# A change to a kernel

A Trainium2 kernel in raw Bass. Each change is traced through the code before it is run; then its result is given, and at the end why.

## The inputs

From the reference program:

~~~python
D_MODEL = 1024
BATCH = 1
SEQ = 256
DEPTH = 2
GRID_W = 64
CTX_LEN = 256
EPS = 1e-6
ROPE_THETA = 10000.0
Q_BLOCK = 128
FOURIER_WIDTH = D_MODEL // 4
FOURIER_GROUPS = 4
FOURIER_GROUP_DIM = FOURIER_WIDTH // FOURIER_GROUPS
DIFF_WIDTH = D_MODEL - FOURIER_WIDTH
DIFF_HEAD_DIM = 64
DIFF_V_DIM = 2 * DIFF_HEAD_DIM
DIFF_HEADS = DIFF_WIDTH // DIFF_V_DIM
IN_WIDTH_EVEN = 3 * DIFF_WIDTH + FOURIER_WIDTH
ATTN_SCALE = DIFF_HEAD_DIM ** -0.5
LAMBDA_STD = 0.1
CONV_WIDTH = 31
D_FF = -(-8 * D_MODEL // (3 * 256)) * 256
N_A_LAYERS = DEPTH // 2
N_B_LAYERS = DEPTH - N_A_LAYERS
D_RNN = D_MODEL
RG_HEADS = 4
RG_BLOCK = D_RNN // RG_HEADS
CONV_W = 4
RG_C = 8.0
HEAD_DIM = 128
N_HEADS = D_MODEL // HEAD_DIM
D_ATT = N_HEADS * HEAD_DIM
MOBA_BLOCK = 256
MOBA_TOPK = 3
Q_CHUNK = 16
NEG_INF = -1e30
_drawn_inputs = setup_inputs
def setup_inputs(seed=0):
    out = dict(first_inputs(seed))
    for name, value in second_inputs(seed + 1).items():
        if name != "x":
            out[name + "_2"] = value
    return out
def setup_inputs(seed=0):
    import zlib
    import numpy as np
    out = dict(_drawn_inputs(seed))
    spreads = {}
    factors = {'ev_lambda_q2': 8.0,
     'od_pw1_b': 8.0,
     'od_dw_b': 6.042,
     'od_ln_g': 3.55,
     'od_ln_b': 7.726,
     'od_pw2_b': 5.187,
     'norm_g_2': 5.685,
     'rg_conv_b_2': 7.574,
     'rg_b_a_2': 8.0,
     'rg_b_x_2': 8.0,
     'kv_norm_g_2': 8.0,
     'kv_mod_b_2': 8.0,
     'final_norm_g_2': 2.795}
    for name, (base, spread) in spreads.items():
        noise = np.random.default_rng([zlib.crc32(name.encode()), seed]).standard_normal(out[name].shape)
        drawn = base * np.exp(spread * noise) if base else spread * noise
        out[name] = jnp.asarray(drawn.astype(out[name].dtype))
    for name, factor in factors.items():
        out[name] = (out[name] * factor).astype(out[name].dtype)
    return out
~~~

## The kernel

This version passes the check below. Parts that the changes do not touch are left out, as marked.

~~~python
from contextlib import ExitStack
import concourse.bass as bass
from concourse import mybir
F32 = mybir.dt.float32
R32 = mybir.dt.float32r
BF16 = mybir.dt.bfloat16
ALU = mybir.AluOpType
ACT = mybir.ActivationFunctionType
AX_X = mybir.AxisListType.X
P = 128
D = 1024
KT = D // P
S = 256
NT = S // P
EPS = 1e-6
D_FF = 2816
DIFF_W = 768
HEADS = DIFF_W // P
# ... lines 19 to 59 left out
WHOLE = {"ss": NT, "ms": 1, "rstd": 1, "xn": NT, "tr": 2 * KT, "full": KT, "hi": KT, "lo": KT}
SPLIT = {"full": KT, "hi": KT, "lo": KT}
TILED = {"ss": 2 * NT, "ms": NT, "rstd": NT, "xn": NT, "tr": NT * KT, "full": NT * KT, "hi": NT * KT, "lo": NT * KT}
RESCALED = {"ss": 2 * NT, "ms": NT, "rstd": NT, "xn": NT}
GATED = {"diag": 1, "gmm": 1, "gate": 2}
PRODUCT = {**GATED, "part": 2}
STEPS = [("n_x", WHOLE), ("n_ctx", WHOLE),
         ("sub", {"ss": 12, "ms": 1, "rstd": 1, "xn": NT, "tr": 2 * HEADS, "full": HEADS, "hi": HEADS, "lo": HEADS}),
# ... lines 68 to 70 left out
         ("n_rg", {**TILED, "ss": NT}), ("rg", SPLIT), ("rg_out", PRODUCT), ("n_kv", TILED), ("n_att", {"tr": 2 * KT, **SPLIT}),
         ("ao", {"tr": 2 * KT, "hi": KT, "lo": KT}), ("att_out", PRODUCT), ("n_last", RESCALED), ("last", GATED)]
# ... lines 73 to 76 left out
        STEPS_BEFORE[_kind, _stage] = _seen.get(_kind, 0)
        _seen[_kind] = _seen.get(_kind, 0) + _count
ADDS = dict(STEPS)
AFTER_DENSE = ((4, 5), (2, 3))
AFTER_FFN = ((2, 4), (3, 5))
# ... lines 82 to 87 stand in the diff
    with ExitStack() as ctx:
        sems = {}
        def sem(name):
            if name not in sems:
                sems[name] = ctx.enter_context(nc.semaphore(name))
            return sems[name]
        def seen(kind, stage, n):
            return sem(kind), STEPS_BEFORE[kind, stage] + n
        ARENA = 16512
        def place(name, shape, offset, dtype=F32):
            return nc.alloc_sbuf_tensor_at(name, shape, dtype, offset=ARENA + offset)
        KB = 1024
# ... lines 100 to 104 left out
        BIG = 116 * KB
        xT_hi = place("xT_hi", [P, KT, S], 164 * KB, R32)
        xT_lo = place("xT_lo", [P, KT, S], 172 * KB, R32)
        x = place("x", [P, NT, D], 180 * KB)
        S1 = 188 * KB
        xn = place("xn", [P, NT, D], S1)
# ... lines 111 to 121 left out
        ident = small("ident", [P, P])
# ... lines 123 to 132 left out
        ss = small("ss", [P, 12])
# ... lines 134 to 140 left out
        rsum = small("rsum", [P, 2, 2])
# ... lines 142 to 151 left out
        ctxT_hi = place("ctxT_hi", [P, KT, S], BIG + 32 * KB, R32)
        ctxT_lo = place("ctxT_lo", [P, KT, S], BIG + 40 * KB, R32)
        qT = place("qT", [P, HEADS, S], BIG)
        kT = place("kT", [P, HEADS, KEYS], BIG + 6 * KB)
        v_tok = place("v_tok", [P, 4, DIFF_W], BIG + 18 * KB)
        f_tok = place("f_tok", [P, NT, S], BIG + 30 * KB)
        rope_cos = place("rope_cos", [P, 512], 196 * KB)
        rope_sin = place("rope_sin", [P, 512], 198 * KB)
        rot = place("rot", [P, 2, 512], S1)
        k_ctx = place("k_ctx", [P, 2, 512], S1 + 4 * KB)
        prob = place("prob", [P, 2, 2, 512], BIG + 32 * KB)
        diff = place("diff", [P, 2, 512], BIG + 40 * KB)
        diffT = place("diffT", [P, 2, 4, P], BIG + 44 * KB)
# ... lines 165 to 171 stand in the diff
        silu_g = place("silu_g", [P, NT, 256], BIG)
        hid = place("hid", [P, NT, 256], BIG + 2 * KB)
        hT_hi = place("hT_hi", [P, 2, S], BIG + 4 * KB, R32)
        hT_lo = place("hT_lo", [P, 2, S], BIG + 6 * KB, R32)
        zeros = place("zeros", [P, 512], BIG + 8 * KB, BF16)
# ... lines 177 to 194 left out
        y_full = place("y_full", [P, KT, S], S1)
# ... lines 196 to 208 left out
        bank = [ctx.enter_context(nc.psum_tensor(f"bank{i}", [P, 512], F32)) for i in range(8)]
# ... lines 210 to 212 left out
        s_hi, s_lo, s_used = sem("w_hi"), sem("w_lo"), sem("w_used")
        s_step, s_red, s_cols = sem("job_step"), sem("job_reduced"), sem("job_cols")
# ... lines 215 to 222 left out
        def _(sp):
# ... lines 224 to 299 left out
            for t in range(NT):
                sp.wait_ge(sem("result"), t + 1)
                sp.dma_start(out[0, t * P:(t + 1) * P, :], xn[:, t, :]).then_inc(sem("stored"), 16)
            sp.wait_ge(sem("stored"), 16 * NT)
        @block.gpsimd
        def _(pool):
# ... lines 306 to 331 left out
                    pool.wait_ge(sem("rot"), 16)
# ... lines 333 to 335 left out
            pool.wait_ge(sem("rot"), 16)
# ... lines 337 to 354 left out
            for n in range(2 * NT):
                t, cols = n // 2, slice(512 * (n % 2), 512 * (n % 2) + 512)
                pool.tensor_tensor(x[:, t, cols], x[:, t, cols], bias_gate[:, cols], ALU.add).then_inc(sem("x_bias"), 1)
# ... lines 358 to 387 left out
        def _(act):
            def split_hi(u, i=None):
                if u >= UNITS:
                    return
                n = u + ADA0
                act.wait_ge(landed[n % N_LAND], at(32 * (n // N_LAND + 1), i, 32))
                if u >= N_SPLIT:
                    act.wait_ge(s_used, at(u - N_SPLIT + 1, i, 6))
                act.activation(w_hi[u % N_SPLIT][:, :], w_land[n % N_LAND][:, :], ACT.Copy).then_inc(s_hi, 1)
            def norm_square(stage, src, junk):
                for t in range(NT):
                    act.activation(junk[:, t, :], src[:, t, :], ACT.Square,
                                   accum_out=ss[:, t:t + 1]).then_inc(sem("ss"), 1)
            def half_squares(stage, residual_steps, ns=range(2 * NT), tiles_first=False):
                for n in ns:
                    t, c = (n // 2, n % 2) if tiles_first else (n % 2, n // 2)
                    act.wait_ge(sem("xres"), residual_steps + n + 1)
                    if n >= 2:
                        act.wait_ge(*seen("ss", stage, n - 1))
                    act.activation(sq_half[:, n % 2, :], x[:, t, 512 * c:512 * c + 512], ACT.Square,
                                   accum_out=ss[:, 2 * t + c:2 * t + c + 1]).then_inc(sem("ss"), 1)
            def full_hi(stage, full, hi, ks=range(KT)):
                for n, k in enumerate(ks):
                    act.wait_ge(*seen("full", stage, n + 1))
                    act.activation(hi[:, k, :], full[:, k, :], ACT.Copy).then_inc(sem("hi"), 1)
            def tile_hi(stage, full, hi, unit, residual_steps=None):
                for n in range(NT * KT):
# ... lines 415 to 420 left out
                    act.activation(hi[:, k, t * P:t * P + P], full[:, k, t * P:t * P + P], ACT.Copy).then_inc(sem("hi"), 1)
            def gate_copy(stage, dst=None, b=4):
                dst = gate if dst is None else dst
                act.wait_ge(*seen("gmm", stage, 1))
                for h in range(2):
                    act.activation(dst[:, 512 * h:512 * h + 512], bank[b + h][:, :], ACT.Copy).then_inc(sem("gate"), 1)
# ... lines 427 to 450 left out
            act.dma_start(ident[:, :], t_in["k_ident"]).then_inc(sem("ident_in"), 16)
# ... lines 452 to 462 left out
            norm_square("n_x", x, xn)
# ... lines 464 to 471 left out
            act.activation(ada_rows[:, 0, :], bank[0][:, :], ACT.Copy).then_inc(sem("ada0_rows"), 1)
            act.wait_ge(sem("ada0_used"), ADA0)
            act.activation(ada_rows[:, 1, :], bank[1][:, :], ACT.Copy).then_inc(sem("ada0_rows"), 1)
            split_hi(0)
            split_hi(1)
            full_hi("n_x", xfull, xT_hi)
            turned = [0]
            def turn_copy(dst, h0, nh, tok):
                n = turned[0]
# ... lines 481 to 487 stand in the diff
                    for t in range(NT):
                        turn_copy(qT, 4 * c, 4 - 2 * c, t * P)
                if c in (2, 3):
                    for src in range(2):
                        for t in range(NT):
                            turn_copy(kT, 4 * (c - 2), 4 - 2 * (c - 2), (S if src == 0 else 0) + t * P)
            for c in range(5):
                if c == 2:
# ... lines 496 to 498 left out
                    act.activation(sp_c[:, 1, :], sp_c[:, 0, :], ACT.Exp, scale=-1.0).then_inc(sem("sp_exp"), 1)
                split_hi(2 * c + 2)
# ... lines 501 to 504 left out
                if c == 1:
                    act.wait_ge(sem("four_gmm"), 1)
                    act.activation(four_g[:, :, :, :].rearrange("p c f n -> p (c f n)"), bank[2][:, :], ACT.Copy).then_inc(sem("four_gs"), 1)
                    full_hi("n_ctx", ctx_full, ctxT_hi)
                if c < 2:
                    split_hi(2 * c + 3)
                if c == 1:
# ... lines 512 to 518 stand in the diff
                    for t in range(NT):
                        act.activation(k_ctx[:, t, :], bank[2 + t][:, :], ACT.Copy).then_inc(sem("in_act"), 1)
                if c == 3:
                    act.wait_ge(s_used, 8)
                    act.wait_ge(sem("turn"), 8)
# ... lines 524 to 537 stand in the diff
                    act.wait_ge(sem("d_nb"), n + 1)
                    if n >= 2:
                        act.wait_ge(sem("d_diff"), n - 1)
                    act.activation(prob[:, n % 2, c, :], bank[2 * (n % 2) + c][:, :], ACT.Exp, scale=0.125,
                                   bias=nb[:, n % 2, c:c + 1], accum_out=esum[:, n % 2, c:c + 1]).then_inc(sem("d_exp"), 1)
# ... lines 543 to 565 stand in the diff
                gate_copy(stage)
                if stage == "pw2":
                    gate_copy("pw2b", bias_gate, 6)
                if stage == "att_out":
                    gate_copy("last", last_gate, 6)
                split_hi(BASE[stage] + 4)
                half_squares(after, residual_steps, (0, 1, 2))
                split_hi(BASE[stage] + 5)
# ... lines 574 to 576 left out
            def ffn(layer, loops):
                base = BASE[f"ffn{layer}"]
                off = layer * FCH
                tile_hi(f"n_ffn{layer}", xfull, xT_hi, base + 2, 8 * layer)
                def silu(c, u, i=None):
                    act.wait_ge(s_used, at(u + 2, i, 6))
                    for t in range(NT):
                        act.activation(silu_g[:, t, :], bank[t][:, 0:256], ACT.Silu).then_inc(sem("silu_g"), 1)
                def hidden_hi(c, i=None):
                    act.wait_ge(sem("h_turn"), at(off + c + 1, i, 2))
                    act.activation(hT_hi[:, :, :].rearrange("p k s -> p (k s)"), bank[6][:, :], ACT.Copy).then_inc(sem("hT_hi"), 1)
                silu(0, base)
                split_hi(base + 3)
# ... lines 590 to 610 left out
            def rows_out(stage, dst, chunks):
                for c in chunks:
# ... lines 613 to 615 left out
                    act.wait_ge(s_used, BASE[stage] + 2 * c + 2)
                    if c >= 1:
                        act.wait_ge(sem(f"{stage}_turn"), c)
                    for t in range(NT):
                        act.activation(dst[:, t, :], bank[2 * (c % 2) + t][:, :], ACT.Copy).then_inc(sem(f"{stage}_tok"), 1)
                    yield c
            tile_hi("n_pw1", xfull, xT_hi, BASE["pw1"] + 2, 4)
            for c in rows_out("pw1", ag_tok, range(4)):
# ... lines 624 to 631 left out
                for e in range(2):
                    for n in range(PE_TAPS):
                        w = COL["od_dw_w_a"] + (CONV - PE_TAPS + n) * KT + 2 * c + e
                        act.activation(tap_diag[e][:, n, :], ident[:, :], ACT.Copy, scale=pcol[:, w:w + 1]).then_inc(sem("tap_diag"), 1)
            for k in range(KT):
                act.wait_ge(sem("ln_xc"), k + 1)
                act.activation(csq[:, k, :], conv[:, k, :], ACT.Square).then_inc(sem("ln_sq"), 1)
            for k in range(KT):
# ... lines 640 to 643 left out
                act.activation(xT_hi[:, k, :], xfull[:, k, :], ACT.Copy).then_inc(sem("hi"), 1)
            dense_out("pw2", "n_ffn1", 8)
            ffn(1, (3, 2))
            act.wait_ge(*seen("ss", "n_final", 2 * NT))
            for t in range(NT):
                act.wait_ge(sem("x_final"), t + 1)
                if t == 1:
                    act.wait_ge(*seen("ss", "n_rg", 1))
                act.activation(sq_half[:, :, :].rearrange("p c n -> p (c n)"), x[:, t, :], ACT.Square,
                               accum_out=ss[:, t:t + 1]).then_inc(sem("ss"), 1)
            tile_hi("n_rg", xfull, xT_hi, BASE["rg_in"] + 2)
            base = BASE["rg_in"]
            def rg_rows(c):
                act.wait_ge(s_used, base + 2 * c + 2)
                if c >= 1:
                    act.wait_ge(sem("rg_in_turn"), c)
                for t in range(NT):
                    act.activation(rg_tok[:, t, :], bank[2 * (c % 2) + t][:, :], ACT.Copy).then_inc(sem("rg_in_tok"), 1)
# ... lines 662 to 667 left out
            def rg_sigmoids(g):
# ... lines 669 to 675 left out
                if n == 0:
                    act.wait_ge(sem("rg_conv"), RG_CONV * 4 * (h // 2 + 1))
                    for k in (2 * h, 2 * h + 1):
                        act.wait_ge(sem("rg_sig"), rg_sigs(0, k))
                        act.activation(b_seq[:, k, :], r_gate[:, k, :], ACT.Tanh, scale=sp_c[:, 7, k:k + 1]).then_inc(sem("rg_th"), 1)
# ... lines 681 to 699 left out
            for k in range(KT):
                act.wait_ge(sem("rg_th"), k + 1)
                act.activation(r_gate[:, k, :], r_gate[:, k, :], ACT.Exp, scale=sp_c[:, 7, k:k + 1]).then_inc(sem("rg_a"), 1)
# ... lines 703 to 782 left out
                act.activation(xT_hi[:, k, :], bank[4 + k // 2][:, 256 * (k % 2):256 * (k % 2) + 256], ACT.Copy).then_inc(sem("hi"), 1)
# ... lines 784 to 786 left out
        def _(dve):
# ... lines 788 to 792 left out
            def split_lo(u, i=None):
                if u >= UNITS:
                    return
                n = u + ADA0
                dve.wait_ge(s_hi, at(u + 1, i, 6))
                dve.tensor_tensor(w_lo[u % N_SPLIT][:, :], w_land[n % N_LAND][:, :],
                                  w_hi[u % N_SPLIT][:, :].bitcast(F32), ALU.subtract).then_inc(s_lo, 1)
            def job_units(q, units, i=None):
                c = 0 if JOBS[q] < V_MOD0 else 2
                for j in units:
                    dve.wait_ge(a_landed[j % 2], at(16 * (2 * q + j // 2 + 1), i, 32))
                    for e in range(2):
                        n = 2 * j + e
                        w = a_land[j % 2][:, e * D:e * D + D]
                        if n == 0:
                            if q >= 1:
                                dve.wait_ge(s_red, at(q, i, 1))
                            ins = dve.tensor_scalar(job_sum[:, :], w, silu_c[:, c, n:n + 1], None, ALU.mult)
                        else:
                            dve.wait_ge(s_step, at(8 * q + n, i, 8))
                            ins = dve.scalar_tensor_tensor(out=job_sum[:, :], in0=w, scalar=silu_c[:, c, n:n + 1],
                                                           in1=job_sum[:, :], op0=ALU.mult, op1=ALU.add)
                        ins.then_inc(s_step, 1)
            def job_cols(q, i=None):
                v = JOBS[q]
                dve.wait_ge(s_red, at(q + 1, i, 1))
                if i is None:
                    dst, bias = mcol[:, v * KT:v * KT + KT], pcol[:, v * KT + (32 if v >= V_MOD0 else 0):][:, 0:KT]
                else:
                    dst = mcol[:, bass.ds(i * KT + v * KT, KT)]
                    bias = pcol[:, bass.ds(i * KT + (v * KT + (32 if v >= V_MOD0 else 0)), KT)]
                dve.tensor_tensor(dst, COLS[:, 0:KT], bias, ALU.add).then_inc(s_cols, 1)
# ... lines 825 to 830 left out
                        dve.tensor_scalar(dst[:, t, :], src[:, t, :], rstd[:, t:t + 1], None, ALU.mult).then_inc(sem("xn"), 1)
# ... lines 832 to 839 left out
                                      ALU.subtract).then_inc(sem("lo"), 1)
# ... lines 841 to 864 left out
            def tile_mean(stage, t, squares):
# ... lines 866 to 869 left out
                else:
                    link(dve.tensor_tensor(mean_sq, ss[:, 2 * t:2 * t + 1], ss[:, 2 * t + 1:2 * t + 2], ALU.add))
                    dve.tensor_scalar(mean_sq, mean_sq, 1.0 / D, EPS, ALU.mult, ALU.add).then_inc(sem("ms"), 1)
            def tile_normed(stage, t):
                dve.wait_ge(*seen("rstd", stage, t + 1))
                dve.tensor_scalar(xn[:, t, :], x[:, t, :], rstd[:, t:t + 1], None, ALU.mult).then_inc(sem("xn"), 1)
            def tile_operand(stage, full, hi, lo, shift, banks, between, unit, squares=2 * NT):
                def low(n):
                    t, k = n // KT, n % KT
                    cols = slice(t * P, t * P + P)
                    dve.wait_ge(*seen("hi", stage, n + 1))
                    dve.tensor_tensor(lo[:, k, cols], full[:, k, cols], hi[:, k, cols].bitcast(F32),
                                      ALU.subtract).then_inc(sem("lo"), 1)
                for n in range(NT * KT):
# ... lines 884 to 893 left out
                    if n % 4 == 0:
                        dve.wait_ge(*seen("tr", stage, n + 4))
                    dve.tensor_scalar(full[:, k, t * P:t * P + P], bank[banks[t][k // 4]][:, P * (k % 4):P * (k % 4) + P],
                                      a_col[:, k:k + 1], mc(shift, k, 1), ALU.mult, ALU.add).then_inc(sem("full"), 1)
# ... lines 898 to 906 left out
            dve.tensor_tensor(ada_sel[:, :].rearrange("p (h c) -> p h c", h=2), by_group[:, 0, :, 0:2], by_group[:, 1, :, 0:2],
                              ALU.add).then_inc(sem("ada_sel"), 1)
# ... lines 909 to 915 left out
            for n, dst in enumerate((mcol[:, 0:2 * KT], mcol_ctx[:, :])):
                dve.tensor_tensor(dst.rearrange("p (v h b) -> p v h b", v=2, h=2), turned[:, :, :, :, n], bias0,
                                  ALU.add).then_inc(sem("ada0_cols"), 1)
# ... lines 919 to 925 left out
            def lambda_dots():
# ... lines 927 to 929 left out
                for n in range(2):
                    dve.tensor_tensor_reduce(lam_junk[:, n, :], lam_in[:, 2 * n, :], lam_in[:, 2 * n + 1, :], 1.0, 0.0,
                                             ALU.mult, ALU.add, lam_tmp[:, n:n + 1]).then_inc(sem("lam_dot"), 1)
# ... lines 933 to 935 left out
                dve.scalar_tensor_tensor(out=sp_c[:, 0, :], in0=sp_c[:, 2, :], scalar=2.0, in1=lam,
                                         op0=ALU.mult, op1=ALU.add).then_inc(sem("sp_abs"), 1)
# ... lines 938 to 954 left out
            ITS = [(h, t) for h in range(HEADS) for t in range(NT)]
            def row_max(n):
                b = n % 2
                if n >= 2:
                    dve.wait_ge(sem("d_exp"), 2 * (n - 1))
# ... lines 960 to 965 left out
            def rotate(src, t, n):
# ... lines 967 to 976 left out
                dve.tensor_tensor(o4[:, :, 0, :], c4[:, :, 0, :], s4[:, :, 1, :], ALU.subtract).then_inc(sem("rot"), 1)
                dve.tensor_tensor(o4[:, :, 1, :], s4[:, :, 0, :], c4[:, :, 1, :], ALU.add).then_inc(sem("rot"), 1)
            plan = [((s_used, 2), 0, 512, 0), ((s_used, 4), 2, 256, 2), ((sem("in_lat"), 1), 0, 512, 4),
                    ((sem("in_lat"), 2), 0, 256, 8)]
            def take(c):
# ... lines 982 to 985 left out
                for t in range(NT):
                    if c or t:
                        dve.wait_ge(sem("rot"), 4 * c + 2 * t)
                    rotate(bank[b + t], t, n)
                    if c == 1:
                        dve.tensor_copy(f_tok[:, t, :], bank[b + t][:, 256:512]).then_inc(sem("f_tok"), 1)
                    if c == 3:
                        dve.tensor_copy(v_tok[:, NT + t, 0:256], bank[b + t][:, 256:512]).then_inc(sem("v_lat"), 1)
            split_lo(2)
            norm_stats("n_ctx", ctx_x, ctx_x)
            split_lo(3)
            lambda_dots()
            take(0)
            split_lo(4)
            full_lo("n_ctx", ctx_full, ctxT_hi, ctxT_lo, bank[4:8], lambda k: b_col[:, k:k + 1],
                    lambda k: mcol_ctx[:, k:k + 1], whole=True)
            split_lo(5)
            take(1)
            job_units(0, range(1))
            split_lo(6)
            take(2)
            job_units(0, (1,))
            split_lo(7)
            job_units(0, (2,))
            split_lo(8)
# ... lines 1011 to 1040 stand in the diff
                    row_max(n + 1)
                dve.wait_ge(sem("d_exp"), 2 * n + 2)
                if n >= 2:
                    dve.wait_ge(sem("d_o"), n - 1)
                link(dve.reciprocal(rsum[:, b, :], esum[:, b, :]))
                link(dve.tensor_scalar(rsum[:, b, 1:2], rsum[:, b, 1:2], esum[:, b, 0:1], lam_tmp[:, 5:6], ALU.mult, ALU.mult))
                if n >= 2:
# ... lines 1048 to 1057 stand in the diff
                dve.tensor_tensor(o, o, rstd[:, t * HEADS:t * HEADS + HEADS].unsqueeze(2).broadcast_to([P, HEADS, P]),
# ... lines 1059 to 1064 stand in the diff
                split_lo(BASE[stage] + 3)
                if stage == "out":
                    job_units(3, (0, 1))
                if stage == "pw2":
                    job_units(9, (2, 3))
# ... lines 1070 to 1073 left out
                residual(0, 1, 1, (s_used, BASE[stage] + 2))
                split_lo(BASE[stage] + 4)
                if stage == "out":
                    job_units(3, (2,))
# ... lines 1078 to 1080 left out
                split_lo(BASE[stage] + 5)
                return [(1, 1, 3, (s_used, BASE[stage] + 4))]
            mod_cols(pc("ffn_norm_g", 0, KT), 4)
            left = dense_residual("out", "n_ffn0")
            def ffn(layer, loops, first_job, left):
                base = BASE[f"ffn{layer}"]
                off = layer * FCH
                tile_operand(f"n_ffn{layer}", xfull, xT_hi, xT_lo, 6 * layer + 3, AFTER_DENSE, left, base + 2)
# ... lines 1089 to 1092 left out
                def hidden_lo(c, i=None):
                    dve.wait_ge(sem("hT_hi"), at(off + c + 1, i, 2))
                    dve.tensor_tensor(hT_lo[:, :, :].rearrange("p k s -> p (k s)"), bank[6][:, :],
                                      hT_hi[:, :, :].rearrange("p k s -> p (k s)").bitcast(F32),
                                      ALU.subtract).then_inc(sem("hT_lo"), 1)
# ... lines 1098 to 1103 left out
                dve.wait_ge(s_cols, first_job)
# ... lines 1105 to 1165 left out
            def conv_whole(c):
                dve.wait_ge(sem("conv_pe"), c + 1)
                for k in (2 * c, 2 * c + 1):
                    dve.wait_ge(sem("conv"), last_step[k])
                    dve.tensor_tensor(conv[:, k, :], conv[:, k, :], bank[6][:, 256 * (k % 2):256 * (k % 2) + 256],
                                      ALU.add).then_inc(sem("conv_whole"), 1)
# ... lines 1172 to 1185 left out
            for k in range(KT):
                dve.wait_ge(sem("conv_whole"), k + 1)
                dve.tensor_tensor(conv[:, k, :], conv[:, k, :], mean[:, :], ALU.subtract).then_inc(sem("ln_xc"), 1)
# ... lines 1189 to 1191 left out
            dve.tensor_scalar(ms[:, 0:NT], bank[4][:, 0:S].rearrange("p (t s) -> p t s", t=NT)[:, :, 0], 1.0 / D, EPS,
                              ALU.mult, ALU.add).then_inc(sem("ms"), 1)
            dve.wait_ge(*seen("rstd", "ln", 1))
            for t in range(NT):
                dve.tensor_scalar(rln[:, t * P:t * P + P], ident[:, :], rstd[:, t:t + 1], None, ALU.mult).then_inc(sem("ln_diag"), 1)
# ... lines 1197 to 1200 left out
            for k in range(KT):
                dve.wait_ge(*seen("hi", "ln", k + 1))
                dve.tensor_tensor(xT_lo[:, k, :], xfull[:, k, :], xT_hi[:, k, :].bitcast(F32),
                                  ALU.subtract).then_inc(sem("lo"), 1)
# ... lines 1205 to 1270 left out
            def rg_low(k):
                dve.wait_ge(*seen("hi", "rg", k + 1))
                dve.tensor_tensor(xT_lo[:, k, :], y_full[:, k, :], xT_hi[:, k, :].bitcast(F32),
                                  ALU.subtract).then_inc(sem("lo"), 1)
# ... lines 1275 to 1286 left out
            for stage in ("kv", "att_in"):
                if stage == "att_in":
                    job_cols(16)
                    dve.wait_ge(s_cols, 17)
                    mod_cols(pc("norm_g_2", KT, KT), V_MOD1 + 1)
                    dve.wait_ge(s_used, BASE["att_in"])
# ... lines 1293 to 1340 left out
            for k in range(KT):
                dve.wait_ge(*seen("hi", "ao", k + 1))
                dve.tensor_tensor(xT_lo[:, k, :], bank[4 + k // 2][:, 256 * (k % 2):256 * (k % 2) + 256],
                                  xT_hi[:, k, :].bitcast(F32), ALU.subtract).then_inc(sem("lo"), 1)
# ... lines 1345 to 1350 left out
            for t in range(NT):
                if t == 1:
                    tile_normed("n_last", 1)
                dve.wait_ge(*seen("xn", "n_last", t + 1))
                dve.tensor_tensor(xn[:, t, :], xn[:, t, :], last_gate[:, :], ALU.mult).then_inc(sem("result"), 1)
        @block.tensor
        def _(pe):
# ... lines 1358 to 1361 left out
            def unit_wait(u, i=None):
                pe.wait_ge(s_lo, at(u + 1, i, 6))
            def half(u, j, hi, lo, banks, last=None, ready=None, ts=range(NT), ks=range(4), part=False):
                wh = w_hi[u % N_SPLIT][:, :].rearrange("p (k n) -> p k n", k=4)
                wl = w_lo[u % N_SPLIT][:, :].rearrange("p (k n) -> p k n", k=4)
                for t in ts:
                    for k in ks:
                        if ready is not None and ADDS[ready]["lo"] == NT * KT:
                            pe.wait_ge(*seen("lo", ready, KT * t + 4 * j + k + 1))
                        elif ready is not None and t == 0:
                            pe.wait_ge(*seen("lo", ready, min(4 * j + k + 1, ADDS[ready]["lo"])))
                        kt = 4 * j + k
                        ins = three(banks[t][:, :], hi[:, kt, t * P:t * P + P], lo[:, kt, t * P:t * P + P],
                                    wh[:, k, :], wl[:, k, :], kt == 0, kt == KT - 1)
                    if part and j == 1 and t == 0:
                        ins.then_inc(sem("part"), 1)
                if last is not None:
                    ins.then_inc(last, 1)
                return ins
            def turn_norm(stage, src, banks):
                pe.wait_ge(*seen("xn", stage, NT))
                for k in range(KT):
                    for t in range(NT):
                        pe.transpose(banks[k // 2][:, 256 * (k % 2) + t * P:256 * (k % 2) + t * P + P],
                                     src[:, t, k * P:k * P + P], ident[:, :]).then_inc(sem("tr"), 1)
            def turn_tile(stage, t, banks):
                pe.wait_ge(*seen("xn", stage, t + 1))
                for k in range(KT):
                    pe.transpose(bank[banks[t][k // 4]][:, P * (k % 4):P * (k % 4) + P],
                                 xn[:, t, k * P:k * P + P], ident[:, :]).then_inc(sem("tr"), 1)
            def first_chunk(stage, u, banks, turned=False):
                if not turned:
                    turn_tile(stage, 0, banks)
                for j in range(2):
                    unit_wait(u + j)
                    half(u + j, j, xT_hi, xT_lo, bank[0:2], None, stage, (0,))
                turn_tile(stage, 1, banks)
                for j in range(2):
                    half(u + j, j, xT_hi, xT_lo, bank[0:2], s_used, stage, (1,))
            def gate_mm(stage, src=None, b=4):
                src = gate if src is None else src
                pe.wait_ge(*seen("diag", stage, 1))
                for h in range(2):
                    ins = pe.matmul(bank[b + h][:, :], ones[:, :], src[:, 512 * h:512 * h + 512], start=True, stop=True)
                ins.then_inc(sem("gmm"), 1)
# ... lines 1407 to 1412 stand in the diff
                        gate_mm("last", last_gate, 6)
                return mid
            def job_reduce(q, i=None):
                pe.wait_ge(s_step, at(8 * q + 8, i, 8))
                if q >= 1:
                    pe.wait_ge(s_cols, at(q, i, 1))
                for k in range(KT):
                    ins = pe.matmul(COLS[:, k:k + 1], job_sum[:, k * P:k * P + P], ones[:, 0:1], start=True, stop=True)
                ins.then_inc(s_red, 1)
            pe.wait_ge(sem("ident_in"), 16)
            pe.wait_ge(sem("ones"), 2)
            def turn_rows(g, dst):
                pe.wait_ge(sem(f"prow{g}"), 16 * len(ROW_GROUPS[g]))
                n = sum(k for _, k in ROW_GROUPS[g])
                pe.transpose(dst[:, 0:n], prow[0:n, g, :], ident[0:n, 0:n]).then_inc(sem("prow_tr"), 1)
# ... lines 1428 to 1433 left out
            for n in range(ADA0):
# ... lines 1435 to 1442 left out
                if n == 5:
                    turn_rows(1, bank[5])
                    pe.wait_ge(sem("cols_in"), 2)
                    turn_norm("n_x", xn, bank[4:8])
# ... lines 1447 to 1451 left out
            def turn_heads(c):
                nh = 4 if c % 2 == 0 else 2
                rot_need = {0: 4, 1: 8, 2: 12, 3: 16}[c]
                for src in range(1 if c < 2 else 2):
                    for t in range(NT):
                        n = turned[0]
                        turned[0] += 1
                        if src == 0:
                            pe.wait_ge(sem("rot"), rot_need - 2 * (1 - t))
                        else:
                            pe.wait_ge(sem("in_act"), {2: t + 1, 3: 2 + 2 * t + 1}[c])
                        if n >= 2:
# ... lines 1464 to 1476 stand in the diff
                    for j in range(2):
                        u = 2 * c + j
                        if side == 0:
                            unit_wait(u)
                        hi, lo = (xT_hi, xT_lo) if side == 0 else (ctxT_hi, ctxT_lo)
                        if c == 2 and side == 1 and j == 0:
                            pe.wait_ge(*seen("lo", "n_ctx", KT))
                        last = s_used if side == len(events[c]) - 1 else None
                        ins = half(u, j, hi, lo, bank[b:b + 2], last, "n_x" if c == 0 else None)
                    if last is None:
                        ins.then_inc(sem("in_lat"), 1)
                    if c == 1:
                        pe.wait_ge(*seen("full", "n_ctx", KT))
                    if c >= 1 and side == 0:
                        turn_heads(c - 1)
                    if c >= 3 and side == 0:
                        job_reduce(c - 3)
                if c == 0:
# ... lines 1495 to 1497 left out
                    pe.wait_ge(sem("ada0_cols"), 2)
                    for m in range(2):
                        for f in range(2):
                            ins = pe.matmul(bank[2][:, 256 * m + P * f:256 * m + P * f + P], four_c[:, m, :], four_w[:, f, :],
                                            start=True, stop=True)
# ... lines 1503 to 1515 stand in the diff
                b = n % 2
                if n >= 2:
                    pe.wait_ge(sem("d_exp"), 2 * (n - 1))
                for c in range(2):
                    pe.matmul(bank[2 * b + c][:, :], qT[64 * c:64 * c + 64, h, t * P:t * P + P],
# ... lines 1521 to 1567 stand in the diff
                    if before is not None:
                        before(c)
                    u = BASE[stage] + 2 * c
                    banks = bank[2 * (c % 2):2 * (c % 2) + 2]
                    if c == 0 and turn_banks is not None:
                        first_chunk(ready, u, turn_banks, turn_banks == AFTER_DENSE)
                    elif c == 1 and parts and n_chunks == 2:
                        for t in range(NT):
                            for j in range(2):
                                if t == 0:
                                    unit_wait(u + j)
                                last = s_used if t == 1 else None
                                if (t, j) != (1, 1) or norm_after is None:
                                    half(u + j, j, xT_hi, xT_lo, banks, last, None, (t,), part=True)
                                else:
                                    half(u + 1, 1, xT_hi, xT_lo, banks, None, None, (1,), (0, 1))
                                    turn_tile(norm_after, 0, AFTER_DENSE)
                                    half(u + 1, 1, xT_hi, xT_lo, banks, last, None, (1,), (2, 3))
                    else:
                        for j in range(2):
                            unit_wait(u + j)
                            half(u + j, j, xT_hi, xT_lo, banks, s_used, ready if c == 0 else None,
# ... lines 1590 to 1597 left out
            def ffn(layer, loops, first_job):
                base = BASE[f"ffn{layer}"]
                off = layer * FCH
                def up(c, u, i=None):
                    for j in range(2):
                        unit_wait(u + j, i)
                        half(u + j, j, xT_hi, xT_lo, bank[0:2], s_used)
                def down(c, u, i=None, last=False):
                    unit_wait(u, i)
# ... lines 1607 to 1618 left out
                    ins.then_inc(s_used, 1)
# ... lines 1620 to 1764 left out
                                 xn[:, t, k * P:k * P + P], ident[:, :]).then_inc(sem("tr"), 1)
# ... lines 1766 to 1827 left out
                                 ao[:, t, k * P:k * P + P], ident[:, :]).then_inc(sem("tr"), 1)
# ... lines 1829 to 1831 left out
def constants():
    import numpy as np
    ident = np.eye(P, dtype=np.float32)
# ... lines 1835 to 1842 left out
    dft = np.concatenate([np.cos(a), np.sin(a)], axis=1).astype(np.float32)
# ... lines 1844 to 1866 left out
~~~

## The check

Each version is built for the chip and then run in the instruction-level simulator with its race detector on. The run must end, and the outputs must be finite and agree with the reference within bounds. A version can fail by a data race, a semaphore race, a deadlock, NaN or inf, wrong values, a read of memory that it has not written, or a refusal by the build. The simulator fills memory that was never written with NaN and refuses most reads of bytes that still belong to an earlier tile.

## Change 1, to the kernel above

~~~diff
--- before.py
+++ after.py
@@ -82,6 +82,10 @@
 RG_GROUPS = [(0, 0), (0, 1), (1, 0), (1, 1), (0, 2), (0, 3), (1, 2), (1, 3)]
 def rg_sigs(n, k):
     return 2 * RG_GROUPS.index((n, k // 2)) + k % 2 + 1
+def turn_bank(n):
+    return 4 if n < 4 else 4 + n % 2
+def o_bank(n):
+    return 5 if n < 4 else 6 + n % 2
 def at(base, i=None, step=0):
     return base if i is None else i * step + base
 def build(nc, t_in, out):
@@ -165,7 +169,7 @@
         o_tok = place("o_tok", [P, NT, DIFF_W], S1)
         o_full = place("o_full", [P, HEADS, S], BIG + 40 * KB)
         dft = place("dft", [P, NT, 512], 196 * KB)
-        ftT = place("ftT", [P, 2, 512], S1 + 4 * KB)
+        ftT = place("ftT", [P, 2, 512], BIG)
         four_c = place("four_c", [P, 2, P], BIG + 26 * KB)
         four_w = place("four_w", [P, 2, P], BIG + 27 * KB)
         sq_junk = place("sq_junk", [P, 2, P], S1 + 6 * KB)
@@ -481,7 +485,7 @@
                 turned[0] += 1
                 act.wait_ge(sem("turn"), n + 1)
                 act.activation(dst[:, h0:h0 + nh, tok:tok + P],
-                               bank[(4, 6)[n % 2]][:, 0:nh * P].rearrange("p (h s) -> p h s", h=nh),
+                               bank[(4, 6 if n < 8 else 5)[n % 2]][:, 0:nh * P].rearrange("p (h s) -> p h s", h=nh),
                                ACT.Copy).then_inc(sem("turn_out"), 1)
             def turns(c):
                 if c in (0, 1):
@@ -512,7 +516,7 @@
                     act.wait_ge(*seen("lo", "n_ctx", KT))
                 if c >= 1:
                     turns(c - 1)
-                if c >= 2:
+                if c in (2, 3):
                     split_hi(2 * c + 3)
                 if c == 2:
                     act.wait_ge(s_used, 6)
@@ -524,14 +528,6 @@
                     for t in range(NT):
                         act.activation(k_ctx[:, t, 0:256], bank[2 + t][:, 0:256], ACT.Copy).then_inc(sem("in_act"), 1)
                         act.activation(v_tok[:, t, 0:256], bank[2 + t][:, 256:512], ACT.Copy).then_inc(sem("in_act"), 1)
-                if c == 4:
-                    for src, tile in ((0, NT), (1, 0)):
-                        act.wait_ge(*((sem("in_lat"), 3) if src == 0 else (s_used, 10)))
-                        for t in range(NT):
-                            act.activation(v_tok[:, tile + t, 256:768], bank[2 * src + t][:, :], ACT.Copy).then_inc(sem("in_act"), 1)
-            for f in range(2):
-                act.wait_ge(sem("four_ft"), f + 1)
-                act.activation(ftT[:, f, :], bank[4 + f][:, :], ACT.Copy).then_inc(sem("four_fts"), 1)
             ITS = [(h, t) for h in range(HEADS) for t in range(NT)]
             def exps(n):
                 for c in range(2):
@@ -543,23 +539,40 @@
             def head_out(n):
                 h, t = ITS[n]
                 act.wait_ge(sem("d_pv"), n + 1)
-                act.activation(o_tok[:, t, h * P:h * P + P], bank[6 + n % 2][:, 0:P], ACT.Copy,
-                               scale=rsum[:, n % 2, 0:1]).then_inc(sem("d_o"), 1)
+                o = o_tok[:, t, h * P:h * P + P]
+                act.activation(o, bank[o_bank(n)][:, 0:P], ACT.Copy, scale=rsum[:, n % 2, 0:1]).then_inc(sem("d_o"), 1)
+                if n >= 2:
+                    act.wait_ge(*seen("ss", "sub", n - 1))
+                act.wait_ge(sem("d_o"), n + 1)
+                act.activation(sq_junk[:, n % 2, :], o, ACT.Square,
+                               accum_out=ss[:, t * HEADS + h:t * HEADS + h + 1]).then_inc(sem("ss"), 1)
+            def late_values(src):
+                act.wait_ge(*((sem("in_lat"), 3) if src == 0 else (s_used, 10)))
+                for t in range(NT):
+                    act.activation(v_tok[:, (NT if src == 0 else 0) + t, 256:768], bank[6 + t][:, :], ACT.Copy).then_inc(sem("in_act"), 1)
             exps(0)
-            act.wait_ge(sem("four_y"), 1)
-            for f in range(2):
-                act.activation(xT_hi[:, HEADS + f, :], bank[6][:, 256 * f:256 * f + 256], ACT.Copy).then_inc(sem("four_hi"), 1)
+            late_values(0)
             for n in range(len(ITS)):
                 if n + 1 < len(ITS):
                     exps(n + 1)
                 act.wait_ge(sem("d_turn"), n + 1)
                 if n >= 2:
                     act.wait_ge(sem("d_pv"), n - 1)
-                act.activation(diffT[:, n % 2, :, :].rearrange("p k s -> p (k s)"), bank[4 + n % 2][:, :], ACT.Copy).then_inc(sem("d_diffT"), 1)
+                act.activation(diffT[:, n % 2, :, :].rearrange("p k s -> p (k s)"), bank[turn_bank(n)][:, :], ACT.Copy).then_inc(sem("d_diffT"), 1)
                 if n >= 1:
                     head_out(n - 1)
+                if n == 1:
+                    split_hi(11)
+                if n == 2:
+                    late_values(1)
             head_out(len(ITS) - 1)
+            for f in range(2):
+                act.wait_ge(sem("four_ft"), f + 1)
+                act.activation(ftT[:, f, :], bank[f][:, :], ACT.Copy).then_inc(sem("four_fts"), 1)
             full_hi("sub", o_full, xT_hi, range(HEADS))
+            act.wait_ge(sem("four_y"), 1)
+            for f in range(2):
+                act.activation(xT_hi[:, HEADS + f, :], bank[6][:, 256 * f:256 * f + 256], ACT.Copy).then_inc(sem("four_hi"), 1)
             def dense_out(stage, after, residual_steps):
                 split_hi(BASE[stage] + 2)
                 split_hi(BASE[stage] + 3)
@@ -1011,30 +1024,9 @@
             job_units(0, (3,))
             take(3)
             job_cols(0)
-            job_units(1, (0,))
+            split_lo(9)
             softplus_lambda()
-            split_lo(9)
-            job_units(1, (1,))
-            split_lo(10)
-            job_units(1, (2, 3))
-            job_cols(1)
-            job_units(2, (0,))
-            split_lo(11)
-            job_units(2, range(1, 4))
             row_max(0)
-            for f in range(2):
-                dve.wait_ge(sem("four_hi"), 2)
-                dve.tensor_tensor(xT_lo[:, HEADS + f, :], bank[6][:, 256 * f:256 * f + 256],
-                                  xT_hi[:, HEADS + f, :].bitcast(F32), ALU.subtract).then_inc(sem("four_lo"), 1)
-            job_cols(2)
-            def head_square(n):
-                h, t = ITS[n]
-                dve.wait_ge(sem("d_o"), n + 1)
-                o = o_tok[:, t, h * P:h * P + P]
-                if n >= 2:
-                    dve.wait_ge(*seen("ss", "sub", n - 1))
-                dve.tensor_tensor_reduce(sq_junk[:, n % 2, :], o, o, 1.0, 0.0, ALU.mult, ALU.add,
-                                         ss[:, t * HEADS + h:t * HEADS + h + 1]).then_inc(sem("ss"), 1)
             for n, (h, t) in enumerate(ITS):
                 b = n % 2
                 if n + 1 < len(ITS):
@@ -1048,10 +1040,18 @@
                     dve.wait_ge(sem("d_turn"), n - 1)
                 dve.scalar_tensor_tensor(out=diff[:, b, :], in0=prob[:, b, 1, :], scalar=rsum[:, b, 1:2],
                                          in1=prob[:, b, 0, :], op0=ALU.mult, op1=ALU.add).then_inc(sem("d_diff"), 1)
-                if n >= 2:
-                    head_square(n - 2)
-            for n in (len(ITS) - 2, len(ITS) - 1):
-                head_square(n)
+                if n == 0:
+                    split_lo(10)
+                    job_units(1, (0,))
+                if n == 1:
+                    job_units(1, (1, 2))
+                if n == 2:
+                    split_lo(11)
+                    job_units(1, (3,))
+                if n == 5:
+                    job_cols(1)
+                if n in (5, 7, 9, 11):
+                    job_units(2, ((n - 5) // 2,))
             norm_stats("sub", None, None, 12, P)
             for t in range(NT):
                 o = o_tok[:, t, :].rearrange("p (h e) -> p h e", h=HEADS)
@@ -1059,6 +1059,13 @@
                                   ALU.mult).then_inc(sem("xn"), 1)
             link(dve.tensor_scalar(a_col[:, 0:1], pc("ev_subln_g"), SUB_SCALE, None, ALU.mult))
             full_lo("sub", o_full, xT_hi, xT_lo, bank[2:5], lambda k: a_col[:, 0:1], None, range(HEADS), 12)
+            dve.wait_ge(sem("four_hi"), 2)
+            for f in range(2):
+                dve.tensor_tensor(xT_lo[:, HEADS + f, :], bank[6][:, 256 * f:256 * f + 256],
+                                  xT_hi[:, HEADS + f, :].bitcast(F32), ALU.subtract).then_inc(sem("four_lo"), 1)
+            job_cols(2)
+            dve.wait_ge(s_cols, 3)
+            dve.wait_ge(sem("four_ft"), 2)
             gate_diag("out", mc(2))
             def dense_residual(stage, after):
                 split_lo(BASE[stage] + 2)
@@ -1407,6 +1414,8 @@
             def gate_mid(stage):
                 def mid():
                     gate_mm(stage)
+                    if stage == "out":
+                        pe.wait_ge(sem("four_lo"), 2)
                     if stage == "pw2":
                         gate_mm("pw2b", bias_gate, 6)
                     if stage == "att_out":
@@ -1464,13 +1473,13 @@
                             pe.wait_ge(sem("turn_out"), n - 1)
                         buf = rot if src == 0 else k_ctx
                         for h in range(nh):
-                            ins = pe.transpose(bank[(4, 6)[n % 2]][:, h * P:h * P + P], buf[:, t, h * P:h * P + P], ident[:, :])
+                            ins = pe.transpose(bank[(4, 6 if n < 8 else 5)[n % 2]][:, h * P:h * P + P], buf[:, t, h * P:h * P + P], ident[:, :])
                         ins.then_inc(sem("turn"), 1)
             turned = [0]
             bank_read = [[("ada0_rows", 2)], [("cols_in", 5)], [("rot", 4)], [("rot", 8), ("f_tok", 2)], [("rot", 12)],
                          [("in_act", 2)], [("rot", 16), ("v_lat", 2)], [("in_act", 6)]]
-            events = [[(0, 0)], [(1, 2)], [(2, 0), (3, 2)], [(4, 0), (5, 2)], [(6, 0), (7, 2)]]
-            for c in range(5):
+            events = [[(0, 0)], [(1, 2)], [(2, 0), (3, 2)], [(4, 0), (5, 2)]]
+            for c in range(4):
                 for side, (event, b) in enumerate(events[c]):
                     for name, n in bank_read[event]:
                         pe.wait_ge(sem(name), n)
@@ -1503,13 +1512,6 @@
                     ins.then_inc(sem("four_gmm"), 1)
                     turn_norm("n_ctx", ctx_x, bank[4:8])
                     pe.wait_ge(sem("four_gs"), 1)
-            pe.wait_ge(sem("dft_in"), 16)
-            pe.wait_ge(sem("f_tok"), 2)
-            pe.wait_ge(sem("turn_out"), 12)
-            for f in range(2):
-                for t in range(NT):
-                    ins = pe.matmul(bank[4 + f][:, :], f_tok[:, t, f * P:f * P + P], dft[:, t, :], start=t == 0, stop=t == NT - 1)
-                ins.then_inc(sem("four_ft"), 1)
             ITS = [(h, t) for h in range(HEADS) for t in range(NT)]
             def scores(n):
                 h, t = ITS[n]
@@ -1521,47 +1523,81 @@
                               kT[64 * c:64 * c + 64, h, :], start=True, stop=True).then_inc(sem("d_s"), 1)
             def turn_diff(n):
                 pe.wait_ge(sem("d_diff"), n + 1)
-                if n >= 2:
-                    pe.wait_ge(sem("d_diffT"), n - 1)
+                if n == 0:
+                    pe.wait_ge(sem("turn_out"), 12)
+                elif n == 5:
+                    pe.wait_ge(sem("d_o"), 4)
+                else:
+                    pe.wait_ge(sem("d_diffT"), n if n < 5 else n - 1)
                 for k in range(4):
-                    ins = pe.transpose(bank[4 + n % 2][:, k * P:k * P + P], diff[:, n % 2, k * P:k * P + P], ident[:, :])
+                    ins = pe.transpose(bank[turn_bank(n)][:, k * P:k * P + P], diff[:, n % 2, k * P:k * P + P], ident[:, :])
                 ins.then_inc(sem("d_turn"), 1)
             def diff_v(n):
                 h, t = ITS[n]
                 pe.wait_ge(sem("d_diffT"), n + 1)
-                if n >= 2:
-                    pe.wait_ge(sem("d_o"), n - 1)
+                if n == 0:
+                    pe.wait_ge(sem("turn_out"), 12)
+                elif n in (4, 5):
+                    pe.wait_ge(sem("in_act"), 10)
+                else:
+                    pe.wait_ge(sem("d_o"), n if n < 4 else n - 1)
                 for k in range(4):
-                    ins = pe.matmul(bank[6 + n % 2][:, 0:P], diffT[:, n % 2, k, :], v_tok[:, k, h * P:h * P + P],
+                    ins = pe.matmul(bank[o_bank(n)][:, 0:P], diffT[:, n % 2, k, :], v_tok[:, k, h * P:h * P + P],
                                     start=k == 0, stop=k == 3)
                 ins.then_inc(sem("d_pv"), 1)
-            pe.wait_ge(sem("in_act"), 10)
+            def late_value_products(src, j):
+                u = 8 + j
+                if src == 0:
+                    unit_wait(u)
+                hi, lo = (xT_hi, xT_lo) if src == 0 else (ctxT_hi, ctxT_lo)
+                return half(u, j, hi, lo, bank[6:8], s_used if src == 1 else None)
+            pe.wait_ge(sem("turn_out"), 8)
+            pe.wait_ge(s_cols, 1)
+            late_value_products(0, 0)
+            pe.wait_ge(sem("rot"), 16)
             pe.wait_ge(sem("v_lat"), 2)
             scores(0)
+            pe.wait_ge(sem("in_act"), 6)
             scores(1)
+            turn_heads(3)
+            late_value_products(0, 1).then_inc(sem("in_lat"), 1)
+            for n in range(len(ITS)):
+                if n + 2 < len(ITS):
+                    scores(n + 2)
+                turn_diff(n)
+                if n == 6:
+                    pe.wait_ge(s_cols, 2)
+                if n >= 1:
+                    diff_v(n - 1)
+                if n == 0:
+                    pe.wait_ge(sem("in_act"), 8)
+                    late_value_products(1, 0)
+                if n == 1:
+                    late_value_products(1, 1)
+                if n == 4:
+                    pe.wait_ge(sem("in_act"), 10)
+                    job_reduce(1)
+            diff_v(len(ITS) - 1)
+            pe.wait_ge(sem("dft_in"), 16)
+            pe.wait_ge(sem("f_tok"), 2)
+            pe.wait_ge(sem("d_exp"), 2 * len(ITS))
+            for f in range(2):
+                for t in range(NT):
+                    ins = pe.matmul(bank[f][:, :], f_tok[:, t, f * P:f * P + P], dft[:, t, :], start=t == 0, stop=t == NT - 1)
+                ins.then_inc(sem("four_ft"), 1)
+            pe.wait_ge(sem("d_o"), len(ITS))
+            job_reduce(2)
+            pe.wait_ge(*seen("xn", "sub", NT))
+            for h in range(HEADS):
+                for t in range(NT):
+                    pe.transpose(bank[2 + h // 2][:, 256 * (h % 2) + t * P:256 * (h % 2) + t * P + P],
+                                 o_tok[:, t, h * P:h * P + P], ident[:, :]).then_inc(sem("tr"), 1)
             pe.wait_ge(sem("four_fts"), 2)
             for f in range(2):
                 for n in range(2):
                     ins = pe.matmul(bank[6][:, 256 * f:256 * f + 256], four_g[:, n, f, :],
                                     ftT[:, f, 256 * n:256 * n + 256], start=n == 0, stop=n == 1)
             ins.then_inc(sem("four_y"), 1)
-            job_reduce(2)
-            for n in range(len(ITS)):
-                if n + 2 < len(ITS):
-                    scores(n + 2)
-                turn_diff(n)
-                if n == 1:
-                    pe.wait_ge(sem("four_lo"), 2)
-                if n == 2:
-                    pe.wait_ge(s_cols, 3)
-                if n >= 1:
-                    diff_v(n - 1)
-            diff_v(len(ITS) - 1)
-            pe.wait_ge(*seen("xn", "sub", NT))
-            for h in range(HEADS):
-                for t in range(NT):
-                    pe.transpose(bank[2 + h // 2][:, 256 * (h % 2) + t * P:256 * (h % 2) + t * P + P],
-                                 o_tok[:, t, h * P:h * P + P], ident[:, :]).then_inc(sem("tr"), 1)
             def dense(stage, n_chunks, ready=None, after=None, before=None, parts=True, job=(), turn_banks=None,
                       norm_after=None, mid=None):
                 for c in range(n_chunks):
~~~

### Trace

1. The hunks, in order.
   - `turn_bank` and `o_bank` are added. Attention transposes use bank 4 for n<4, then 4/5; PV products use bank 5 for n<4, then 6/7.
   - `ftT` moves from `S1 + 4 * KB` to `BIG`.
   - Head turns 8..11 use banks 4/5 instead of 4/6.
   - ACT: `split_hi(11)` leaves the chunk loop. The value copies become `late_values`, reading banks 6/7. `head_out` takes over the squares. The Fourier copies move to the end.
   - DVE: `split_lo(9..11)` and jobs 1 and 2 are spread through the attention loop. `head_square` goes and `four_lo` moves later.
   - PE: the chunk loop becomes `range(4)`. `late_value_products` (units 8, 9; banks 6/7) is interleaved with the attention. The Fourier and `job_reduce` calls move.

2. Banks 6 and 7 for the latent values: does anything still hold them? Turns n<8 used bank 6, and `pe.wait_ge(sem("turn_out"), 8)` covers them. `pe.wait_ge(s_cols, 1)` covers the job 0 columns if COLS lies there; its line is left out. Turns 8..11 stay in banks 4 and 5, so the open accumulation in banks 6/7 between `late_value_products(0, 0)` and `(0, 1)` meets no start flag in those banks. The Trainium skill's PSUM page says that such a flag clears bits only over its own bank and quadrants. This closes.

3. Score banks. `scores(0)` writes banks 0 and 1 after `rot` 16 and `v_lat` 2, the last reads of side 0. `scores(1)` writes banks 2 and 3 after `in_act` 6. With two increments at c=2 and four at c=3, 6 is the end of those reads. Head 0 of `kT` comes from turns up to 8, already waited for; heads 4 and 5 are first used after `turn_out` 12 in `turn_diff(0)`. Closed.

4. Attention banks over the trips.
   - `turn_diff(1)` in bank 4 waits for `d_diffT` 1.
   - `diff_v(0)` in bank 5 follows `turn_out` 12, and `diff_v(1)` waits for `d_o` 1.
   - `turn_diff(5)` enters bank 5 after `d_o` 4, so PV result 3 has been read.
   - `diff_v(4)` and `diff_v(5)` enter banks 6/7 after `in_act` 10, the end of `late_values(1)`.
   - At n=6 `s_cols` 2 precedes `diff_v(5)`.
   - At n=11, `turn_diff(11)` waits for `d_diffT` 10.

   These close.

5. Can ACT and PE block each other? `exps(0)` needs only scores 0 and the row maximum. `late_values(0)` needs `in_lat` 3, issued by PE after `turn_heads(3)`; ACT runs `turns(3)` earlier, at c=4. PE trip 0 then needs `in_act` 8, which ACT gives. `late_values(1)` at ACT n=2 needs `s_used` 10, given at PE n=1. `split_hi(11)` at ACT n=1 depends on N_SPLIT, whose line is left out; with 3 slots it needs `s_used` 9, given at PE n=0. Job 1 has all 16 steps on DVE by n=2, before `job_reduce(1)` at PE n=4. No cycle appears.

6. SBUF lifetime of the context operand. `late_value_products(1, j)` reads `ctxT_hi` and `ctxT_lo`. Their places are `BIG + 32 * KB` and `BIG + 40 * KB`, each [128, 8, 256] at 4 bytes, so 8 KiB: offsets 32..40 and 40..48 KiB past BIG, 1 KiB per k. The attention buffers are:
   - `prob` at `BIG + 32 * KB`, 2·2·512·4 = 8 KiB, offsets 32..40;
   - `diff` at `BIG + 40 * KB`, 4 KiB, 40..44;
   - `diffT` at `BIG + 44 * KB`, 4 KiB, 44..48.

   The three buffers cover exactly the two context operands. In the old order the side 1 products of chunk 4 came first, and ACT waited for `(s_used, 10)` before `exps(0)`. Does a new wait replace that order?

7. The first writes and reads. `exps(0)` writes `prob[:, 0, c, :]`, offsets 32..36, which are `ctxT_hi` k=0..3. ACT then runs `late_values(0)`, whose copies bring `in_act` to 8. PE at n=0 executes `pe.wait_ge(sem("in_act"), 8)` and then `late_value_products(1, 0)`, which reads `hi[:, 0..3]`. The probabilities are therefore already there on every schedule. Also `turn_diff(0)` waits for `d_diff` 1, so `diff[:, 0]` (offsets 40..42, `ctxT_lo` k=0,1) has been overwritten. The old value waits went with the removed `c == 4` blocks, and the moved calls restore none of them.

8. Are all these overlaps at least ordered? DVE's write of `diff[:, 1]` covers 42..44, `ctxT_lo` k=2,3. For n=1 it waits for `d_exp` 4; its `d_turn` and `d_o` waits begin at n=2. `d_exp` 4 does not follow `late_value_products(1, 0)`, whose own completion signal is `s_used` 9. So DVE may write k=2,3 while PE reads them. Likewise `exps(2)` writes offsets 32..36 again after `d_diff` 1 and its row maximum; `scores(2)` precedes `late_value_products(1, 0)` on PE, so it gives no order either.

9. The second half, n=1: `late_value_products(1, 1)` reads k=4..7. `exps(1)` has filled offsets 36..40, since `turn_diff(1)` waits for `d_diff` 2. `diffT[:, 0]` (44..46) is ordered before by `d_diffT` 1 in `diff_v(0)`. `diffT[:, 1]` (46..48) is written by ACT after `d_turn` 2 and, for n=1, nothing else; PE reads `ctxT_lo` k=6,7 after issuing that turn. Unordered again. If the first conflict were not reported, the upper 512 value columns of the context tokens would be wrong.

10. Remaining places, briefly. `ftT` at BIG covers 4 KiB of `qT`; its ACT copy follows `four_ft`, which PE raises after `d_exp` 24, so all scores have read `qT`. The Fourier matmuls into banks 0 and 1 follow the same wait. `four_y` in bank 6 is issued after `d_o` 12. ACT's Square with an accumulator output from SBUF is the form the kernel uses elsewhere, and `d_o` n+1 orders it after the copy. DVE waits for `four_hi` 2 before the low halves, and PE waits for `four_lo` 2 in `gate_mid` before proceeding. Nothing further is needed from these.

11. Weighing. The overwritten `ctxT_hi` is certain and would give finite wrong values in the output. The unordered pairs, `diff[:, 1]` against `ctxT_lo` k=2,3, `exps(2)` against `ctxT_hi` k=0..3 and `diffT[:, 1]` against k=6,7, also exist whatever the timing, because no semaphore chain joins them. They arise within the first attention trips, long before any output is compared, so the race detector should report first. A data race is the forecast, with wrong values as the alternative.

Verdict before the run: it fails with a data race (chance of passing: 4 in 100).

### Result

The version read memory that it had not written, or went out of bounds.

~~~text
RuntimeError: Attempt to read data for sbuf tensor ctxT_hi_100 (id: 57) accessed memory that's potentially conflicting with
  - prob_110 (line 102, 
~~~

## Trying a fix

Steps 6 and 7 found it: ctxT_hi_100 (id 57) is read by late_value_products(1, 0) after exps(0) overwrote it through prob_110. The message breaks off after line 102. Steps 8 and 9 cover diff and diffT. The attention buffers need bytes already dead: the latent operands xT_hi and xT_lo.

~~~diff
--- before.py
+++ after.py
@@ -164,7 +164,7 @@
         rot = place("rot", [P, 2, 512], S1)
         k_ctx = place("k_ctx", [P, 2, 512], S1 + 4 * KB)
-        prob = place("prob", [P, 2, 2, 512], BIG + 32 * KB)
-        diff = place("diff", [P, 2, 512], BIG + 40 * KB)
-        diffT = place("diffT", [P, 2, 4, P], BIG + 44 * KB)
+        prob = place("prob", [P, 2, 2, 512], 164 * KB)
+        diff = place("diff", [P, 2, 512], 172 * KB)
+        diffT = place("diffT", [P, 2, 4, P], 176 * KB)
         o_tok = place("o_tok", [P, NT, DIFF_W], S1)
         o_full = place("o_full", [P, HEADS, S], BIG + 40 * KB)
~~~

exps(0) and diff[:, 0] touch only k=0..3, whose latent product precedes scores(0). exps(1) and diffT follow late_values(0), which waits for in_lat 3; diff[:, 1] follows d_exp 4. The final operand writes follow full and tr, after the last buffer reads. Context operands survive until o_full. The risks are a left-out tile in 164..180 KB, a tracker coarser than bytes, and a load order on SP that a later trip could block on. Chance of passing: 77 in 100.

The patched version passed the check.

The run confirms that the version passes with `prob`, `diff` and `diffT` at 164, 172 and 176 KB; the patched version was not run on a chip. It tested the three moves together, so none is proven alone. The patch cures the fault with no added wait, and keeps the order of instructions that change 1 introduced. The failing message names only `ctxT_hi` and `prob`; that the read is `late_value_products(1, 0)` and the write `exps(0)` is inferred from the printed code. "Bytes already dead" is false for k=4..7 of `xT_hi` and `xT_lo` when `exps(0)` runs: `late_value_products(0, 1)` reads them later, and the new places are safe because the buffers reach those bytes only after `in_lat` 3. That left-out tiles spare 164..180 KB was guessed.

## Why change 1 failed

The deciding rule is the check's stated refusal of bytes that belong to another tile, applied to the code's offsets. In the kernel before the change ACT waited for `(s_used, 10)`, the end of the context products, before `exps(0)`. A chip would be harmed: by the code's own order the matmul multiplies probabilities as context activations, so the values would be wrong (not run).

The trace in hindsight. Steps 6 and 7 reached the cause; step 11 chose the wrong outcome. Step 7's last sentence is false as written: `late_values` keeps both old waits, `in_lat` 3 and `(s_used, 10)`, and what was lost is their place before `exps(0)`. Step 11 called the overwritten `ctxT_hi` certain, then forecast a race because the unordered pairs "also exist whatever the timing". It assumed that an ordered overwrite would show only as wrong values, although the check's own text says that the simulator "refuses most reads of bytes that still belong to an earlier tile".

The chain in step 7 makes it certain that the first late context matmul reads overwritten bytes. The race that step 8 names on `ctxT_hi` needs that same read.

Step 8's claim for `diff[:, 1]`, like step 9's for `diffT[:, 1]`, goes beyond the message: the printed waits show no order, but no run reported either pair. The patched version has none of these conflicts, because all three buffers have left the context operands' bytes. The recounted offsets, `in_act` 6, 8 and 10, and `d_exp` 24 hold. Two details do not, without bearing on the fault: `split_lo(9)` stands before the attention loop, not in it as step 1 says, and the 16 of step 5 is the count of `s_step` over jobs 0 and 1, eight steps each.

To carry over. When a change moves a read later past the first write of a buffer whose bytes overlap it, or moves that write earlier, check whether the write is ordered before the read. If it is, expect this check to refuse most such reads rather than report a race or wrong values.
